# A change to a kernel

A Trainium2 kernel in raw Bass. Each change is traced through the code before it is run; then its result is given, and at the end why.

## The inputs

From the reference program:

~~~python
D_MODEL = 1024
BATCH = 1
SEQ = 256
DEPTH = 1
CHUNK = 64
Q_BLOCK = 128
DA_HEADS = 8
DA_HEAD_DIM = 64
SB_HEADS = 16
SB_HEAD_DIM = 64
DA_QK = DA_HEADS * DA_HEAD_DIM
DA_V = DA_HEADS * 2 * DA_HEAD_DIM
SB_W = SB_HEADS * SB_HEAD_DIM
IN_SIZES = (DA_QK, DA_QK, DA_QK, DA_QK, DA_V, SB_W, SB_W, SB_W, D_MODEL, D_MODEL)
IN_COLS = sum(IN_SIZES)
N_EXPERTS = 32
TOP_K = 4
D_EXPERT = D_MODEL
SWIGLU_LIMIT = 7.0
SWIGLU_ALPHA = 1.702
EXPERT_BLOCK = 256
EPS = 1e-6
kernel_name = "hybrid_diffattn_stickbreak_moe_adaln"
_drawn_inputs = setup_inputs
def setup_inputs(seed: int = 0) -> dict:
    key = jax.random.key(seed)
    ks = jax.random.split(key, 24)
    f32 = jnp.float32
    D, E, F = D_MODEL, N_EXPERTS, D_EXPERT
    nrm = lambda k, shape, s: jax.random.normal(k, shape, f32) * s
    return {
        "x": nrm(ks[0], (BATCH, SEQ, D), 1.0),
        "c": nrm(ks[1], (BATCH, D), 1.0),
        "w_ada": nrm(ks[2], (DEPTH, D, 6 * D), 0.5 * D ** -0.5),
        "b_ada": nrm(ks[3], (DEPTH, 6 * D), 0.02),
        "norm1_g": 1.0 + nrm(ks[4], (DEPTH, D), 0.02),
        "w_in": nrm(ks[5], (DEPTH, D, IN_COLS), D ** -0.5),
        "lam_q1": nrm(ks[6], (DEPTH, DA_HEAD_DIM), 0.1),
        "lam_k1": nrm(ks[7], (DEPTH, DA_HEAD_DIM), 0.1),
        "lam_q2": nrm(ks[8], (DEPTH, DA_HEAD_DIM), 0.1),
        "lam_k2": nrm(ks[9], (DEPTH, DA_HEAD_DIM), 0.1),
        "subln_g": 1.0 + nrm(ks[10], (DEPTH, 2 * DA_HEAD_DIM), 0.02),
        "w_pa": nrm(ks[11], (DEPTH, DA_V, D), DA_V ** -0.5),
        "w_pb": nrm(ks[12], (DEPTH, SB_W, D), SB_W ** -0.5),
        "w_o": nrm(ks[13], (DEPTH, D, D), D ** -0.5),
        "norm2_g": 1.0 + nrm(ks[14], (DEPTH, D), 0.02),
        "router_w": nrm(ks[15], (DEPTH, D, E), D ** -0.5),
        "router_b": nrm(ks[16], (DEPTH, E), 0.01),
        "w_gu": nrm(ks[17], (DEPTH, E, D, 2 * F), D ** -0.5),
        "b_gu": nrm(ks[18], (DEPTH, E, 2 * F), 0.02),
        "w_down": nrm(ks[19], (DEPTH, E, F, D), F ** -0.5),
        "b_down": nrm(ks[20], (DEPTH, E, D), 0.02),
        "final_g": 1.0 + nrm(ks[21], (D,), 0.02),
    }
def setup_inputs(seed=0):
    import zlib
    import numpy as np
    out = dict(_drawn_inputs(seed))
    spreads = {}
    factors = {'norm1_g': 3.512,
     'lam_q1': 4.032,
     'lam_k2': 8.0,
     'subln_g': 10.862,
     'b_gu': 8.0,
     'b_down': 34.804,
     'final_g': 20.578,
     'norm2_g': 3.26,
     'router_b': 4.493}
    for name, (base, spread) in spreads.items():
        noise = np.random.default_rng([zlib.crc32(name.encode()), seed]).standard_normal(out[name].shape)
        drawn = base * np.exp(spread * noise) if base else spread * noise
        out[name] = __import__('jax').numpy.asarray(drawn.astype(out[name].dtype))
    for name, factor in factors.items():
        out[name] = (out[name] * factor).astype(out[name].dtype)
    return out
~~~

## The kernel

This version passes the check below. Parts that the changes do not touch are left out, as marked.

~~~python
import math
from contextlib import ExitStack
import concourse.bass as bass
import numpy as np
from concourse import mybir
F32 = mybir.dt.float32
I32 = mybir.dt.int32
ALU = mybir.AluOpType
ACT = mybir.ActivationFunctionType
AX = mybir.AxisListType
P = 128
D = 1024
T = 256
KT = D // P
TT = T // P
DH = 64
DAH, SBH = 8, 16
CHUNKMASK = 64
NE, TOPK = 32, 4
# ... lines 20 to 23 left out
CW = 512
ADA_1, ADA = 4, 12
ADA_COLS = 2048
ADA_PARTS = 3
GROUPS = ([("in", g) for g in range(4)]
# ... lines 29 to 36 left out
R_C, R_N1, R_N2, R_ADA, R_SUB, R_LQ, R_LK, R_END = 0, 8, 16, 24, 72, 73, 74, 75
M_SH1, M_SC1, M_G1, M_SH2, M_SC2, M_G2 = (8 * n for n in range(6))
class Order:
    def __init__(self, engine, sem):
        self.engine, self.sem, self.base, self.steps = engine, sem, 0, 0
    def then(self, instruction):
        instruction.then_inc(self.sem, 1)
        self.steps += 1
        self.engine.wait_ge(self.sem, self.base + self.steps)
    def start_at(self, base):
        self.base, self.steps = base, 0
def build(nc, x, c, w_ada, b_ada, norm1_g, w_in, lam_q1, lam_k1, lam_q2, lam_k2, subln_g, w_pa, w_pb, w_o,
          norm2_g, router_w, router_b, w_gu, b_gu, w_down, b_down, final_g, out):
    ctx = ExitStack()
    with ctx:
        def sb(name, shape, dt=F32):
            return ctx.enter_context(nc.sbuf_tensor(name, shape, dt))
        def sem(name):
            return ctx.enter_context(nc.semaphore(name))
        gu_ring = sb("gu_ring", [P, 16, 2048])
        down_ring = sb("down_ring", [P, 4, 2048])
        qkT = down_ring[:, :, :].rearrange("p s n -> p (s n)").rearrange("p (i b t) -> p i b t", i=2, b=16)
        v_sb = gu_ring[:, 8:10, :].rearrange("p i (t n) -> p i t n", t=TT)
# ... lines 60 to 72 stand in the diff
        at = [0]
        def part(n):
            at[0] += n
# ... lines 76 to 79 left out
        rows = scratch[:, at[0]:at[0] + CW]
# ... lines 81 to 93 left out
        x_raw, g_raw, u_raw, y_sb, g2b = part(512), part(512), part(512), part(512), part(512)
# ... lines 95 to 98 left out
        ident = sb("ident", [P, P])
        ones = sb("ones", [P, P])
        before = sb("before", [P, P])
# ... lines 102 to 106 left out
        vec = sb("vec", [P, R_END])
        bgu = sb("bgu", [P, NE, 16])
# ... lines 109 to 118 left out
        rw_sb = sb("rw_sb", [P, KT, NE])
        rb_sb = sb("rb_sb", [1, NE])
# ... lines 121 to 125 left out
        over = sb("over", [NE, 4])
        passes_f = sb("passes_f", [1, 2, NE])
        passes = sb("passes", [1, 2, NE], I32)
# ... lines 129 to 141 stand in the diff
        bdown_in = sem("bdown_in")
        fg_in = sem("fg_in")
        out_done = sem("out_done")
        filled = sem("filled")
# ... lines 146 to 148 left out
        sigmoid_ready = sem("sigmoid_ready")
        gu_used = sem("gu_used")
        down_used = sem("down_used")
# ... lines 152 to 157 stand in the diff
        sq_done = sem("sq_done")
        ms_ready = sem("ms_ready")
# ... lines 160 to 188 left out
        mixed_done = sem("mixed_done")
# ... lines 190 to 211 left out
        takenT_done = sem("takenT_done")
# ... lines 213 to 215 left out
        gT_done = sem("gT_done")
        uT_done = sem("uT_done")
# ... lines 218 to 229 left out
        f_takenT = sem("f_takenT")
# ... lines 231 to 233 left out
        f_guT_done = sem("f_guT_done")
# ... lines 235 to 253 left out
        def wait_group(eng, group, h):
            chunk = 2 * group + h
            eng.wait_ge(slot_in[group_slots(group)[h]], (chunk // 8 + 1) * 16)
        USES = [7] * 4 + [8] * 4 + [0] * 8
        def ada_chunk(kt):
            return down_ring[:, kt, :] if kt < 4 else gu_ring[:, 7 + kt, :]
        def further_passes(eng, expert, one_pass):
            count = eng.value_load(passes[0:1, 0, bass.ds(expert, 1)], min_val=0, max_val=BLOCKS - 1)
            with eng.If(count > 0):
                before_it = eng.value_load(passes[0:1, 1, bass.ds(expert, 1)], min_val=0, max_val=T * TOPK // CAP)
# ... lines 264 to 278 left out
        def _(sp):
            for rows_, src in ((slice(R_C, R_N1), c[0, :].rearrange("(r f) -> r f", f=P)),
                               (slice(R_N1, R_N2), norm1_g[0, :].rearrange("(r f) -> r f", f=P)),
                               (slice(R_N2, R_ADA), norm2_g[0, :].rearrange("(r f) -> r f", f=P)),
# ... lines 283 to 315 stand in the diff
                        kt, cols = 2 * (g % 4) + h, slice(g // 4 * ADA_COLS, (g // 4 + 1) * ADA_COLS)
                        sp.dma_start(gu_ring[:, slot, :], w_ada[0, kt * P:(kt + 1) * P, cols]).then_inc(slot_in[slot], 16)
# ... lines 318 to 346 stand in the diff
                load_item_gu(n * 2 + 1, 1)
                load_item_down(n * 2)
# ... lines 349 to 353 left out
            with sp.Fori(TOGETHER // 2 + 1, PAIRS) as n:
# ... lines 355 to 357 left out
            sp.wait_ge(taken_done, NE + 1)
            sp.dma_start(fgb, final_g.partition_broadcast(P)).then_inc(fg_in, 16)
            for tt in range(TT):
                sp.wait_ge(out_ready, tt + 1)
                sp.dma_start(out[0, tt * P:(tt + 1) * P, :], xres[:, tt, :]).then_inc(out_done, 16)
            sp.wait_ge(out_done, 16 * TT)
        @block.gpsimd
        def _(pool):
# ... lines 366 to 371 left out
            tri(ident[:], 1.0, ALU.not_equal, 0, -1, 1).then_inc(consts, 1)
# ... lines 373 to 387 left out
            for pair in range(SBH // 2 + 1):
                for h in (2 * pair - 2, 2 * pair - 1) if pair else ():
                    pool.wait_ge(sbw_ready, h + 1)
                    causal(sb_a[:, h % 3, :]).then_inc(sbw_masked, 1)
                for h in (2 * pair, 2 * pair + 1) if pair < SBH // 2 else ():
# ... lines 393 to 395 left out
        def _(act):
            own = Order(act, act_own)
            A = nc.scalar.activation
            for row, a, b in ((R_LQ, lam_q1, lam_q2), (R_LK, lam_k1, lam_k2)):
# ... lines 400 to 405 stand in the diff
                  accum_out=stat[:, tt:tt + 1]).then_inc(sq_done, 1)
            act.wait_ge(ms_ready, 1)
# ... lines 408 to 411 left out
            def copy_rows(part_):
                if part_ == 0:
                    act.wait_ge(ada_first, 1)
                else:
                    act.wait_ge(filled, 2 * (POS["ada", 4 * part_ + 3] + 1))
                    act.wait_ge(cols_done, part_)
                A(rows, bank[5][:, :], ACT.Copy).then_inc(rows_ready, 1)
# ... lines 419 to 424 left out
            def empty(g, h, turn):
                act.wait_ge(filled, 2 * POS["in", g] + h + 1)
                branch, n = g // 6, g % 6
                src, scale = bank[turn % 2][:, :], 1.0
# ... lines 429 to 436 left out
                A(dst, src, ACT.Copy, scale=scale).then_inc(emptied, 1)
            def differential(s):
# ... lines 439 to 446 left out
                if s >= 2:
# ... lines 448 to 451 left out
                    A(da_wT[:, h % 2, :], bank[6][:, 0:384], ACT.Copy).then_inc(wT_ready, 1)
# ... lines 453 to 472 left out
            for s in range(24):
                if s % 2 == 1 and s < 16:
                    empty(12 + s // 4, (s // 2) % 2, turn_gate(s // 2))
                elif s % 2 == 1:
                    half, h = (s - 16) // 4, (s // 2) % 2
                    act.wait_ge(filled, 2 * POS["pa", half] + h + 1)
# ... lines 479 to 496 left out
                if s == SBH + 2:
                    act.wait_ge(emptied, EMPTIED_HT + turn_gate(7) + 1)
                    for i in range(2):
                        A(gateT[:, i, :, :], gateT[:, i, :, :], ACT.Sigmoid).then_inc(sigmoid_ready, 1)
            act.wait_ge(g2b_done, 1)
            A(g2b, bank[TURN_G2B % 2][:, :], ACT.Copy).then_inc(emptied, 1)
            for tt in range(TT):
# ... lines 504 to 507 left out
                A(xn[:, tt, :], xres[:, tt, :], ACT.Square, accum_out=stat[:, tt:tt + 1]).then_inc(sq_done, 1)
# ... lines 509 to 516 left out
            def copy_taken(item):
                act.wait_ge(taken_done, item + 1)
                A(x_raw, bank[4][:, :], ACT.Copy).then_inc(xraw_ready, 1)
            def expert(item):
                act.wait_ge(g_done, item + 1)
                A(g_raw, bank[0][:, :], ACT.Copy).then_inc(raw_ready, 1)
                act.wait_ge(gu_used, item * 8 + 8)
                A(u_raw, bank[1][:, :], ACT.Copy).then_inc(raw_ready, 1)
# ... lines 525 to 528 left out
            def further(b, k):
                act.wait_ge(f_taken, k + 1)
                A(x_raw, bank[4][:, :], ACT.Copy).then_inc(f_xraw, 1)
                act.wait_ge(f_gu_done, k + 1)
                A(g_raw, bank[0][:, :], ACT.Copy)
                A(u_raw, bank[1][:, :], ACT.Copy).then_inc(f_raw, 1)
# ... lines 535 to 543 left out
            with act.Fori(0, NE) as n:
                further_passes(act, n, further)
                expert(n)
            A(small[:, 0:1], stat[:, 4:5], ACT.Sqrt)
            for tt in range(TT):
                act.wait_ge(given_added, NE * 4 + 2 * tt + 2)
                A(xn[:, 1, :] if tt else scratch[:, 0:D], xres[:, tt, :], ACT.Square, accum_out=stat[:, tt:tt + 1]
# ... lines 551 to 554 left out
        def _(dve):
# ... lines 556 to 561 left out
                own.then(V.reciprocal(stat[:, 6:8], stat[:, 4:6]))
            dve.wait_ge(vecT_done, 1)
            V.tensor_copy(vec[:], bank[7][:, 0:R_END]).then_inc(vec_ready, 1)
            dve.wait_ge(vec_ready, 1)
# ... lines 566 to 573 stand in the diff
            dve.wait_ge(lam_exp, 2)
            own.then(V.tensor_tensor(lam[:, 2:3], lam[:, 1:2], lam[:, 0:1], ALU.subtract))
            own.then(V.tensor_scalar(lam[:, 2:3], lam[:, 2:3], -LAM_INIT, None, ALU.add))
# ... lines 577 to 579 left out
            own.then(V.memset(dist[0:64, 128 + 192:384], FAR))
            dve.wait_ge(cols_done, 1)
            own.then(V.tensor_tensor(mod[:, 0:16], bank[7][:, 0:16], vec[:, R_ADA:R_ADA + 16], ALU.add))
# ... lines 583 to 591 stand in the diff
                    b = s % 2
                    for m in range(2):
                        dve.wait_ge(scores_done, 2 * s + m + 1)
# ... lines 595 to 654 left out
            for pair in range(SBH // 2 + 2):
                if pair < SBH // 2:
                    if pair:
                        dve.wait_ge(splus_ready, 2 * pair)
# ... lines 659 to 662 left out
                if pair == SBH // 2:
                    dve.wait_ge(filled, 2 * POS["in", 15] + 2)
# ... lines 665 to 667 left out
                if pair >= 2:
                    dve.wait_ge(sbpv_done, 2 * pair - 2)
                    V.tensor_copy(obT[:, pair - 2, :], bank[6 + pair % 2][:, 0:T]).then_inc(obT_ready, 1)
# ... lines 671 to 674 left out
            dve.wait_ge(router_in, 32)
# ... lines 676 to 678 left out
            V.tensor_tensor(rw_sb[:], rw_sb[:], over_experts(a2[:, :]), ALU.mult).then_inc(rw_ready, 1)
# ... lines 680 to 686 left out
            for n in range(4):
                blk = slice(2 * n, 2 * n + 2)
                dst = mergedT[:, blk, :].rearrange("p k t -> p (k t)")
                dve.wait_ge(filled, 2 * POS["pb", 0] + n + 1)
# ... lines 691 to 714 left out
            def add_mixed(n):
                tt, cols = n // 2, slice((n % 2) * 512, (n % 2 + 1) * 512)
                dve.wait_ge(mixed_done, n + 1)
# ... lines 718 to 720 left out
                V.tensor_tensor(xres[:, tt, cols], xres[:, tt, cols], tmp[:, n % 2, :], ALU.add).then_inc(x1_ready, 1)
# ... lines 722 to 764 left out
            def take(item):
                dve.wait_ge(takenT_done, item + 1)
                own.then(V.tensor_tensor(xT, blocks(6), wide(a2[:, :]), ALU.mult))
                V.tensor_tensor(xT, xT, wide(mod[:, M_SH2:M_SH2 + 8]), ALU.add).then_inc(xTe_ready, 1)
# ... lines 769 to 779 left out
            def add_given(item):
                for n in range(4):
                    tt, half = n // 2, n % 2
                    cols = slice(half * 512, (half + 1) * 512)
                    dve.wait_ge(given_done, item * 4 + (n + 5))
                    V.tensor_tensor(xres[:, tt, cols], xres[:, tt, cols], bank[4 + n][:, :], ALU.add
                                    ).then_inc(given_added, 1)
            def expert(item):
                bias = bgu[:, bass.ds(item, 1), :].rearrange("p e r -> p (e r)")
                dve.wait_ge(back_ready, item + 1)
                for tt in range(TT):
                    for a in range(2):
                        last = V.tensor_scalar(gated[:, tt, a, :], iota[:], r1[:, tt, bass.ds(item, 1)],
                                               gates[:, tt, bass.ds(item, 1)], ALU.is_equal, ALU.mult)
# ... lines 794 to 798 left out
                dve.wait_ge(gT_done, item + 1)
# ... lines 800 to 804 left out
                dve.wait_ge(uT_done, item + 1)
                own.then(V.tensor_tensor(u_sb, blocks(3), wide(bias[:, 8:16]), ALU.add))
# ... lines 807 to 813 stand in the diff
            def further(expert, b, k):
                f = further_own
                dve.wait_ge(f_mark, k + 1)
                f.start_at(k * FURTHER)
                bias = bgu[:, bass.ds(expert, 1), :].rearrange("p e r -> p (e r)")
                for tt in range(TT):
                    last = V.tensor_scalar(onehot[:, tt, :], iota[:], float(CAP * b), r1[:, tt, bass.ds(expert, 1)],
# ... lines 821 to 825 left out
                dve.wait_ge(back_ready, expert + 1)
                for tt in range(TT):
                    for a in range(2):
                        last = V.tensor_scalar(gated[:, tt, a, :], onehot[:, tt, :], gates[:, tt, bass.ds(expert, 1)],
# ... lines 830 to 833 left out
                dve.wait_ge(f_takenT, k + 1)
                f.then(V.tensor_tensor(f_xT, blocks(6), wide(a2[:, :]), ALU.mult))
                V.tensor_tensor(f_xT, f_xT, wide(mod[:, M_SH2:M_SH2 + 8]), ALU.add).then_inc(f_xT_ready, 1)
                dve.wait_ge(f_guT_done, k + 1)
# ... lines 838 to 848 left out
                for n in range(4):
                    tt, half = n // 2, n % 2
                    cols = slice(half * 512, (half + 1) * 512)
                    dve.wait_ge(f_given, k * 4 + (n + 1))
                    V.tensor_tensor(xres[:, tt, cols], xres[:, tt, cols], bank[4 + n][:, :], ALU.add).then_inc(f_added, 1)
# ... lines 854 to 859 left out
            with dve.Fori(0, NE) as n:
                own.start_at(n * PER + start)
                further_passes(dve, n, lambda b, k: further(n, b, k))
                expert(n)
# ... lines 864 to 866 left out
            for tt in range(TT):
# ... lines 868 to 873 left out
                V.scalar_tensor_tensor(xres[:, tt, :], xres[:, tt, :], stat[:, 6 + tt:7 + tt], fgb,
                                       op0=ALU.mult, op1=ALU.mult).then_inc(out_ready, 1)
        @block.tensor
        def _(pe):
            M = nc.tensor.matmul
# ... lines 879 to 884 stand in the diff
                         start=True, stop=True)
            last.then_inc(lam_done, 1)
            pe.wait_ge(xn_ready, 2)
            for kt in range(KT):
                for tt in range(TT):
                    last = nc.tensor.transpose(bank[kt // 2][:, (kt % 2) * T + tt * P:(kt % 2) * T + (tt + 1) * P],
                                               xn[:, tt, kt * P:(kt + 1) * P], ident[:])
                if kt % 2:
                    last.then_inc(xT_done, 1)
            def ada_products(kt, chunk):
                for q in range(4):
                    last = M(bank[5][32 * q:32 * q + 32, :], c_cols[:, kt, :], chunk[:, q * CW:(q + 1) * CW],
                             start=kt == 0, stop=kt == KT - 1, skip_group_check=True)
                return last
            def ada_rows(g):
# ... lines 900 to 902 left out
                for h in range(2):
                    wait_group(pe, group, h)
                    last = ada_products(2 * (g % 4) + h, gu_ring[:, group_slots(group)[h], :])
# ... lines 906 to 914 stand in the diff
            for kt in range(KT):
                pe.wait_ge(ada_in[kt], 16)
# ... lines 917 to 922 left out
            def project(g, h, b, turn):
# ... lines 924 to 930 left out
                if g in VALUES:
                    for kt in range(KT) if b == 0 else ():
                        last = M(dst[:, :], hT[:, kt, h * P:(h + 1) * P], group_chunk(group, kt // 4)[:, kt % 4, :],
                                 start=kt == 0, stop=kt == KT - 1)
                        if kt == KT - 1:
                            last.then_inc(filled, 1)
                    return
                cols = slice((2 * h + b) * P, (2 * h + b + 1) * P)
# ... lines 939 to 943 left out
                if b:
                    last.then_inc(filled, 1)
            def differential(s):
                if s < DAH:
                    part, blk = slice(64 * (s % 2), 64 * (s % 2) + 64), s // 2
                    if s >= 1:
                        pe.wait_ge(scores_ready, 2 * s)
                    for m in range(2):
# ... lines 952 to 955 left out
                        M(dst[:, 128:384], q[:, P:T], k, start=True, stop=True).then_inc(scores_done, 1)
                if 2 <= s < DAH + 2:
# ... lines 958 to 961 left out
                    for n in range(3):
                        last = nc.tensor.transpose(bank[6][:, n * P:(n + 1) * P], da_w[:, h % 2, n * P:(n + 1) * P], ident[:])
                    last.then_inc(wT_done, 1)
                if s >= 3:
# ... lines 966 to 969 left out
                    dst, wt = bank[4], da_wT[:, h % 2, :]
                    cols = slice(h * P, (h + 1) * P)
                    M(dst[:, 0:128], wt[:, 0:P], v_sb[:, 0, 0, cols], start=True, stop=True)
                    M(dst[:, 128:256], wt[:, P:2 * P], v_sb[:, 0, 0, cols], start=True, stop=False)
                    M(dst[:, 128:256], wt[:, 2 * P:3 * P], v_sb[:, 0, 1, cols], start=False, stop=True).then_inc(pv_done, 1)
            for g in range(12):
# ... lines 976 to 982 left out
                        ada_columns(1)
                if g >= ADA_1:
# ... lines 985 to 994 stand in the diff
                    pe.wait_ge(scores_ready, 2 * DAH)
                if pair == 1:
                    pe.wait_ge(pv_read, DAH)
                    pe.wait_ge(rows_ready, ADA_PARTS)
                if pair >= 2:
                    pe.wait_ge(sbw_ready, 2 * pair - 2)
                for n in range(2):
                    for i in range(2):
                        h, part = 2 * pair + i, slice(64 * i, 64 * i + 64)
                        q, k = qkT[part, 1, pair, :], qkT[part, 1, 8 + pair, :]
                        z = bank[2 + h % 4]
                        if n == 0:
                            M(z[:, 0:256], k[:, 0:P], q, start=True, stop=False, skip_group_check=True)
                        else:
                            M(z[:, 256:384], k[:, P:T], q[:, P:T], start=False, stop=False, skip_group_check=True
                              ).then_inc(z_done, 1)
            def heads_log(pair):
                for h in (2 * pair, 2 * pair + 1):
                    z, l = bank[2 + h % 4], sb_l[:, h % 3, :]
                    pe.wait_ge(splus_masked, h + 1)
                    M(z[:, 0:384], neg_tri, l, start=False, stop=False, skip_group_check=True)
                    M(z[:, 128:256], neg_ones, l[:, 256:384], start=False, stop=True, skip_group_check=True
                      ).then_inc(logw_done, 1)
            def heads_values(pair):
                pe.wait_ge(sbw_masked, 2 * pair + 2)
# ... lines 1020 to 1023 left out
                if pair >= 2:
                    pe.wait_ge(obT_ready, pair - 1)
                for n in range(2):
                    for i in range(2):
                        h = 2 * pair + i
                        dst = bank[6 + pair % 2][64 * i:64 * i + 64, :]
                        a, cols = sb_a[:, h % 3, :], slice(h * DH, (h + 1) * DH)
# ... lines 1031 to 1036 left out
            def stick_breaking(s):
                pair = s // 2
# ... lines 1039 to 1045 left out
            def branch_block(group, h, b, src, dst):
# ... lines 1047 to 1049 left out
                if b:
                    last.then_inc(filled, 1)
# ... lines 1052 to 1080 left out
            for half in range(2):
# ... lines 1082 to 1084 left out
                for n in range(4):
                    branch_block(group, n // 2, n % 2, obT, bank[2 + 2 * half + n // 2])
                if half == 0:
                    pe.wait_ge(diag_ready, 2 * KT)
                    dst = take_turn(TURN_G2B)
                    for a in range(2):
                        last = M(dst[64 * a:64 * a + 64, :], ones[:, 0:64],
# ... lines 1092 to 1095 left out
                    M(dst[:, 0:KT * NE], ones[:], shifted.rearrange("p k e -> p (k e)"), start=True, stop=True)
                    M(dst[:, KT * NE:(KT + 1) * NE], ones[0:1, :], rb_sb[:], start=True, stop=True).then_inc(shift_done, 1)
            def mix(tt, half, kts):
                dst = bank[(0, 1, 6, 7)[2 * tt + half]]
                for kt in kts:
                    last = M(dst[:, :], mergedT[:, kt, tt * P:(tt + 1) * P],
                             group_chunk(POS["o", half], kt // 4)[:, kt % 4, :], start=kt == 0, stop=kt == KT - 1,
                             skip_group_check=True)
                return last
# ... lines 1105 to 1112 stand in the diff
                pe.wait_ge(x1T_high, tt + 1)
                for kt in range(KT):
                    last = M(bank[4 + tt][:, 0:NE], x1T[:, kt, tt * P:(tt + 1) * P], rw_sb[:, kt, :], start=kt == 0,
# ... lines 1116 to 1124 left out
            last.then_inc(mixed_done, 1)
            pe.wait_ge(shift_ready, 1)
            mix(0, 1, range(KT)).then_inc(mixed_done, 1)
            mix(1, 0, range(KT)).then_inc(mixed_done, 1)
            for half in range(2):
                transpose_x1(0, half, 2)
            mix(1, 1, range(4)).then_inc(filled, 2)
            logits(0)
            transpose_x1(1, 0, 0)
            mix(1, 1, range(4, KT)).then_inc(mixed_done, 1)
# ... lines 1135 to 1137 left out
            M(bank[1][:, 0:NE], before[:], sel[:, 0, :], start=True, stop=True)
            M(bank[1][:, NE:2 * NE], ones[:], sel[:, 0, :], start=True, stop=False)
            M(bank[1][:, NE:2 * NE], before[:], sel[:, 1, :], start=False, stop=True).then_inc(rank_done, 1)
            def take(item, tiles=range(TT)):
                pe.wait_ge(onehot_ready, item + 1)
                for tt in tiles:
                    for a in range(2):
                        last = M(bank[4][64 * a:64 * a + 64, :], onehot[:, tt, :], xn[:, tt, a * 512:(a + 1) * 512],
# ... lines 1146 to 1163 stand in the diff
                    last = nc.tensor.transpose(bank[5][:, tt * P:(tt + 1) * P],
                                               gated[:, tt, :, :].rearrange("p a s -> p (a s)"), ident[:])
                last.then_inc(back_done, 1)
            def give(item):
                pe.wait_ge(y_ready, item + 2)
                pe.wait_ge(back_ready, item + 2)
                for n in range(4):
                    tt, a = n // 2, n % 2
                    rows_ = slice(64 * a, 64 * a + 64)
                    M(bank[4 + n][:, :], back[rows_, tt * P:(tt + 1) * P], y_sb[rows_, :], start=True, stop=True
                      ).then_inc(given_done, 1)
            def expert(item, half, fills):
                pe.wait_ge(xTe_ready, item + 1)
                def gate_up(kt, parts):
                    for f in parts:
                        a = f % 2
                        last = M(bank[f // 2][64 * a:64 * a + 64, :], xT[:, kt % 4, kt // 4, :],
                                 gu_ring[:, 8 * half + kt, f * 512:(f + 1) * 512],
                                 start=kt == 0, stop=kt == KT - 1, skip_group_check=True)
                    if f == 3:
                        last.then_inc(gu_used, 1)
# ... lines 1185 to 1191 stand in the diff
                        gate_up(kt, (0, 1))
                    if kt == 1:
# ... lines 1194 to 1217 stand in the diff
                pe.wait_ge(y_ready, expert + 1)
                pe.wait_ge(back_ready, expert + 1)
                pe.wait_ge(f_onehot, k + 1)
                for tt in range(TT):
                    for a in range(2):
                        last = M(bank[4][64 * a:64 * a + 64, :], onehot[:, tt, :], xn[:, tt, a * 512:(a + 1) * 512],
# ... lines 1224 to 1233 stand in the diff
                                 gu_ring[:, 8 * half + kt, f * 512:(f + 1) * 512],
# ... lines 1235 to 1242 stand in the diff
                                               gated[:, tt, :, :].rearrange("p a s -> p (a s)"), ident[:])
# ... lines 1244 to 1251 stand in the diff
                                 start=kt == 0, stop=kt == KT - 1, skip_group_check=True)
                last.then_inc(f_down_done, 1)
                pe.wait_ge(f_back_ready, k + 1)
                pe.wait_ge(f_y_ready, k + 1)
                for n in range(4):
                    tt, a = n // 2, n % 2
                    rows_ = slice(64 * a, 64 * a + 64)
                    M(bank[4 + n][:, :], f_back[rows_, tt * P:(tt + 1) * P], f_y[rows_, :], start=True, stop=True
                      ).then_inc(f_given, 1)
                pe.wait_ge(f_added, k * 4 + 4)
                nc.tensor.transpose(bank[2][:, 0:P], ident[:], ident[:])
            for tt in range(TT):
                last = M(bank[2][0:NE, 0:1], sel[:, tt, :], ones[:, 0:1], start=tt == 0, stop=tt == TT - 1)
# ... lines 1265 to 1267 left out
            M(bank[3][0:1, 0:NE], over[:, 3:4], ident[0:NE, 0:NE], start=True, stop=True)
            M(bank[3][0:1, NE:2 * NE], over[:, 3:4], before[0:NE, 0:NE], start=True, stop=True).then_inc(passes_done, 1)
# ... lines 1270 to 1291 left out
~~~

## The check

Each version is built for the chip and then run in the instruction-level simulator with its race detector on. The run must end, and the outputs must be finite and agree with the reference within bounds. A version can fail by a data race, a semaphore race, a deadlock, NaN or inf, wrong values, a read of memory that it has not written, or a refusal by the build. The simulator fills memory that was never written with NaN and refuses most reads of bytes that still belong to an earlier tile.

## Change 1, to the kernel above

~~~diff
--- before.py
+++ after.py
@@ -60,13 +60,13 @@
         hT = gu_ring[:, 10, :].rearrange("p (k t) -> p k t", k=KT)
         g1b = gu_ring[:, 10, 0:D]
         g1diag = gu_ring[:, 10, D:2 * D].rearrange("p (k n) -> p k n", k=KT)
-        gateT = gu_ring[:, 11:13, :].rearrange("p i (k t) -> p i k t", k=KT)
-        oaT = gu_ring[:, 13, :].rearrange("p (k t) -> p k t", k=KT)
-        obT = gu_ring[:, 14, :].rearrange("p (k t) -> p k t", k=KT)
-        da_w = gu_ring[:, 14, 0:768].rearrange("p (b n) -> p b n", b=2)
-        da_wT = gu_ring[:, 14, 768:1536].rearrange("p (b n) -> p b n", b=2)
-        mergedT = gu_ring[:, 15, :].rearrange("p (k t) -> p k t", k=KT)
-        oa = gu_ring[:, 15, :].rearrange("p (t n) -> p t n", t=TT)
+        gateT = gu_ring[:, 12:14, :].rearrange("p i (k t) -> p i k t", k=KT)
+        oaT = gu_ring[:, 14, :].rearrange("p (k t) -> p k t", k=KT)
+        obT = gu_ring[:, 15, :].rearrange("p (k t) -> p k t", k=KT)
+        da_w = gu_ring[:, 15, 0:768].rearrange("p (b n) -> p b n", b=2)
+        da_wT = gu_ring[:, 15, 768:1536].rearrange("p (b n) -> p b n", b=2)
+        mergedT = gu_ring[:, 11, :].rearrange("p (k t) -> p k t", k=KT)
+        oa = gu_ring[:, 11, :].rearrange("p (t n) -> p t n", t=TT)
         xres = sb("xres", [P, TT, D])
         xn = sb("xn", [P, TT, D])
         scratch = sb("scratch", [P, 5120])
@@ -129,13 +129,15 @@
         small = sb("small", [P, 8])
         first_of = ident[:, 0:P:32]
         vt = xn[0:R_END, 0, 0:P]
+        vt_pairs = xn[0:12, 1, 0:2 * P]
         fgb = xn[:, 0, :]
-        bgu_rows = gu_ring[:, 15, 0:512].rearrange("p (a f) -> p a f", a=2)
+        bgu_rows = gu_ring[:, 11, 0:512]
         bank = [ctx.enter_context(nc.psum_tensor(f"bank{n}", [P, 512], F32)) for n in range(8)]
         slot_in = [sem(f"slot_in{n}") for n in range(16)]
-        down_in = [sem(f"down_in{n}") for n in range(4)]
+        down_in = [sem(f"down_in{n}") for n in range(2)]
         ada_in = [sem(f"ada_in{n}") for n in range(KT)]
         small_in = sem("small_in")
+        pairs_in = sem("pairs_in")
         bgu_in = sem("bgu_in")
         x_in = sem("x_in")
         router_in = sem("router_in")
@@ -152,6 +154,7 @@
         consts = sem("consts")
         pool_own = sem("pool_own")
         vecT_done = sem("vecT_done")
+        pairsT_done = sem("pairsT_done")
         vec_ready = sem("vec_ready")
         lam_done = sem("lam_done")
         lam_exp = sem("lam_exp")
@@ -283,33 +286,34 @@
                                (slice(R_ADA, R_SUB), b_ada[0, :].rearrange("(r f) -> r f", f=P)),
                                (slice(R_SUB, R_LQ), subln_g[0:1, :])):
                 sp.dma_start(xn[rows_, 0, 0:P], src).then_inc(small_in, 16)
-            def load_gu(expert, half, kt):
-                sp.dma_start(gu_ring[:, 8 * half + kt, :],
-                             w_gu[0, bass.ds(expert, 1), kt * P:(kt + 1) * P, :].rearrange("a p n -> p (a n)")
-                             ).then_inc(slot_in[8 * half + kt], 16)
-            def load_down(expert, j):
-                sp.dma_start(down_ring[:, j, :], w_down[0, bass.ds(expert, 1), j * 2 * P:(j + 1) * 2 * P, :]
-                             .rearrange("a (p k) n -> p (a k n)", k=2)).then_inc(down_in[j], 16)
+            def load_gu(expert, half, j):
+                first = 8 * half + 2 * j
+                sp.dma_start(gu_ring[:, first:first + 2, :].rearrange("p r n -> p (r n)"),
+                             w_gu[0, bass.ds(expert, 1), j * 2 * P:(j + 1) * 2 * P, :]
+                             .rearrange("a (p r) n -> p (a r n)", r=2)).then_inc(slot_in[first], 16)
+            def load_down(expert, a):
+                sp.dma_start(down_ring[:, 2 * a:2 * a + 2, :].rearrange("p s n -> p (s n)"),
+                             w_down[0, bass.ds(expert, 1), a * 4 * P:(a + 1) * 4 * P, :]
+                             .rearrange("a (p r) n -> p (a r n)", r=4)).then_inc(down_in[a], 16)
             for kt in range(KT):
                 sp.dma_start(ada_chunk(kt), w_ada[0, kt * P:(kt + 1) * P, 0:ADA_COLS]).then_inc(ada_in[kt], 16)
             weights = {"in": w_in, "pa": w_pa, "pb": w_pb, "o": w_o}
             for n, (w, g) in enumerate(GROUPS):
-                if n == 4:
-                    sp.dma_start(bgu_rows, b_gu[0, :, :].rearrange("e (r f) -> (e r) f", f=2 * P)
-                                  .rearrange("(a p) f -> p a f", p=P)).then_inc(bgu_in, 16)
-                    sp.dma_start(rw_sb[:], router_w[0, :, :].rearrange("(k p) e -> p k e", p=P)).then_inc(router_in, 16)
-                    sp.dma_start(rb_sb[:], router_b[0:1, :]).then_inc(router_in, 16)
                 if n == len(GROUPS) - 1:
                     sp.wait_ge(sbpv_done, SBH)
                     for half in range(2):
                         sp.dma_start(y_sb[64 * half:64 * half + NE, :], b_down[0, :, half * 512:(half + 1) * 512]
                                      ).then_inc(bdown_in, 16)
-                    for j in range(4):
-                        load_down(0, j)
-                    for kt in range(2):
-                        load_gu(1, 1, kt)
+                    for a in range(2):
+                        load_down(0, a)
+                    load_gu(1, 1, 0)
                 if n >= 4:
                     sp.wait_ge(filled, 2 * (n - 3))
+                if n == 4:
+                    sp.dma_start(bgu_rows, b_gu[0, :, :].rearrange("e (x f) -> (e x) f", f=4 * P)).then_inc(bgu_in, 16)
+                    sp.dma_start(rw_sb[:].rearrange("p (j r) e -> p j (r e)", r=2),
+                                 router_w[0, :, :].rearrange("(j p r) e -> p j (r e)", p=P, r=2)).then_inc(router_in, 16)
+                    sp.dma_start(rb_sb[:], router_b[0:1, :]).then_inc(router_in, 16)
                 for h in range(2):
                     slot = group_slots(n)[h]
                     if w == "ada":
@@ -318,29 +322,27 @@
                     else:
                         sp.dma_start(group_chunk(n, h), weights[w][0, h * 512:(h + 1) * 512, g * CW:(g + 1) * CW]
                                      .rearrange("(k p) n -> p k n", p=P)).then_inc(slot_in[slot], 16)
-            for kt in range(KT):
-                if kt == 4:
+            for j in range(4):
+                if j == 2:
                     sp.wait_ge(merged_ready, 4)
-                    for k in range(3, 7):
-                        load_gu(1, 1, k)
-                if kt % 2 == 0:
-                    if kt < 6:
-                        sp.wait_ge(filled, 2 * (len(GROUPS) - 3 + kt // 2))
-                    else:
-                        sp.wait_ge(mixed_done, 4)
-                load_gu(0, 0, kt)
+                    for pair in (2, 3):
+                        load_gu(1, 1, pair)
+                if j < 3:
+                    sp.wait_ge(filled, 2 * (len(GROUPS) - 3 + j))
+                else:
+                    sp.wait_ge(mixed_done, 4)
+                load_gu(0, 0, j)
             sp.wait_ge(x1_ready, 4)
             sp.wait_ge(g2b_done, 1)
-            for kt in (2, 7):
-                load_gu(1, 1, kt)
+            load_gu(1, 1, 1)
             def load_item_gu(item, half):
-                for kt in range(KT):
-                    sp.wait_ge(gu_used, item * 8 + (kt - 15))
-                    load_gu(item, half, kt)
+                for j in range(4):
+                    sp.wait_ge(gu_used, item * 8 + (2 * j - 14))
+                    load_gu(item, half, j)
             def load_item_down(item):
-                for j in range(4):
-                    sp.wait_ge(down_used, item * 4 + (j - 3))
-                    load_down(item, j)
+                for a in range(2):
+                    sp.wait_ge(down_used, item * 2 + (a - 1))
+                    load_down(item, a)
             load_item_gu(2, 0)
             load_item_down(1)
             with sp.Fori(1, TOGETHER // 2) as n:
@@ -400,6 +402,9 @@
                 act.dma_start(xn[row:row + 1, 0, 0:DH], a[0:1, :]).then_inc(small_in, 16)
                 act.dma_start(xn[row:row + 1, 0, DH:P], b[0:1, :]).then_inc(small_in, 16)
             act.dma_start(xres[:, :, :], x[0, :, :].rearrange("(t p) n -> p t n", p=P)).then_inc(x_in, 16)
+            act.dma_start(vt_pairs[0:4, :], norm2_g[0, :].rearrange("(r f) -> r f", f=2 * P)).then_inc(pairs_in, 16)
+            act.dma_start(vt_pairs[4:12, :], b_ada[0, M_SH2 * P:M_G2 * P].rearrange("(r f) -> r f", f=2 * P)
+                          ).then_inc(pairs_in, 16)
             act.wait_ge(x_in, 16)
             for tt in range(TT):
                 A(hT[:, 4 * tt:4 * tt + 4, :], xres[:, tt, :].rearrange("p (k t) -> p k t", k=4), ACT.Square,
@@ -566,8 +571,14 @@
             V.tensor_tensor(lam[:, 3:4], vec[:, R_LQ:R_LQ + 1], vec[:, R_LK:R_LK + 1], ALU.mult).then_inc(vec_ready, 1)
             V.tensor_scalar(nsub[:], vec[:, R_SUB:R_SUB + 1], 1.0 - LAM_INIT, None, ALU.mult).then_inc(vec_ready, 1)
             V.tensor_copy(c_cols, vec[:, R_C:R_C + KT].unsqueeze(2).to_broadcast([P, KT, 32])).then_inc(vec_ready, 1)
+            dve.wait_ge(pairsT_done, 1)
+            by_pairs = bank[7][:, P:P + 24].rearrange("p (r n) -> p r n", r=2)
+            V.tensor_copy(vec[:, R_N2:R_N2 + KT].rearrange("p (j r) -> p r j", r=2), by_pairs[:, :, 0:4])
+            own.then(V.tensor_copy(vec[:, R_ADA + M_SH2:R_ADA + M_G2].rearrange("p (j r) -> p r j", r=2),
+                                   by_pairs[:, :, 4:12]))
             root_mean(1, 1)
             dve.wait_ge(vecT_done, 1)
+            dve.wait_ge(pairsT_done, 1)
             for tt in range(TT):
                 V.tensor_scalar(xn[:, tt, :], xres[:, tt, :], stat[:, 6 + tt:7 + tt], None, ALU.mult
                                 ).then_inc(xn_ready, 1)
@@ -583,9 +594,8 @@
             V.scalar_tensor_tensor(a1[:], mod[:, M_SC1:M_SC1 + 8], 1.0, vec[:, R_N1:R_N1 + 8],
                                    op0=ALU.add, op1=ALU.mult).then_inc(mod_ready, 1)
             dve.wait_ge(bgu_done, 1)
-            for a in range(2):
-                V.tensor_copy(bgu[:, a * NE // 2:(a + 1) * NE // 2, :].rearrange("p e (r i) -> p i (e r)", i=2),
-                              bank[6][:, a * 256:(a + 1) * 256].rearrange("p (i n) -> p i n", i=2)).then_inc(vec_ready, 1)
+            V.tensor_copy(bgu[:].rearrange("p e (x j) -> p j e x", j=4),
+                          bank[6][:, :].rearrange("p (j e x) -> p j e x", j=4, x=4)).then_inc(vec_ready, 1)
             SPAN = [slice(0, 128), slice(128, 384)]
             for s in range(DAH + 3):
                 if s < DAH:
@@ -807,7 +817,7 @@
                 own.then(V.tensor_scalar(u_sb, u_sb, LIMIT, -LIMIT, ALU.min, ALU.max))
                 V.scalar_tensor_tensor(act_sb, u_sb, 1.0, sig, op0=ALU.add, op1=ALU.mult).then_inc(act_ready, 1)
                 take(item + 1)
-                dve.wait_ge(down_used, item * 4 + 4)
+                dve.wait_ge(down_used, item * 2 + 2)
                 V.tensor_tensor(y_sb, bank[7][:, :], g2b, ALU.mult).then_inc(y_ready, 1)
             further_own = Order(dve, f_own)
             FURTHER = 1 + 3 + 1 + 1 + 1 + 1 + 1
@@ -879,6 +889,10 @@
             pe.wait_ge(consts, 2)
             pe.wait_ge(small_in, 9 * 16)
             nc.tensor.transpose(bank[7][:, 0:R_END], vt, ident[0:R_END, 0:R_END]).then_inc(vecT_done, 1)
+            pe.wait_ge(pairs_in, 32)
+            for r in range(2):
+                last = nc.tensor.transpose(bank[7][:, P + 12 * r:P + 12 * r + 12], vt_pairs[:, r:2 * P:2], ident[0:12, 0:12])
+            last.then_inc(pairsT_done, 1)
             pe.wait_ge(vec_ready, 2)
             for n in range(2):
                 last = M(bank[(7, 4)[n]][:, 256:257], ones[64 * n:64 * n + 64, :], lam[64 * n:64 * n + 64, 3:4],
@@ -906,9 +920,13 @@
                 last.then_inc(filled, 2)
             def ada_columns(part_):
                 pe.wait_ge(rows_ready, part_ + 1)
-                for blk in range(4):
-                    cols = slice(16 * part_ + blk, 16 * part_ + blk + 13, 4)
-                    last = M(bank[7][:, cols], rows[:, blk * P:(blk + 1) * P], first_of, start=True, stop=True)
+                for q in (0, 2):
+                    in_pairs = 4 * part_ + q in (M_SH2 // 4, M_SC2 // 4)
+                    for blk in range(4):
+                        cols = slice(16 * part_ + 4 * q + blk, 16 * part_ + 4 * q + blk + 5, 4)
+                        first = 2 * P * (blk // 2) + blk % 2
+                        block_rows = rows[:, first:first + 2 * P - 1:2] if in_pairs else rows[:, blk * P:(blk + 1) * P]
+                        last = M(bank[7][:, cols], block_rows, first_of[:, q:q + 2], start=True, stop=True)
                 last.then_inc(cols_done, 1)
             pe.wait_ge(vec_ready, 4)
             pe.wait_ge(lam_exp, 2)
@@ -985,10 +1003,8 @@
                     ada_rows(g)
                 if g == 3:
                     pe.wait_ge(bgu_in, 16)
-                    for a in range(2):
-                        for i in range(2):
-                            last = nc.tensor.transpose(bank[6][:, (2 * a + i) * P:(2 * a + i + 1) * P],
-                                                       bgu_rows[:, a, i:2 * P:2], ident[:])
+                    for n in range(4):
+                        last = nc.tensor.transpose(bank[6][:, n * P:(n + 1) * P], bgu_rows[:, n:4 * P:4], ident[:])
                     last.then_inc(bgu_done, 1)
             def heads_z(pair):
                 if pair == 0:
@@ -1105,8 +1121,9 @@
             def transpose_x1(tt, half, b):
                 pe.wait_ge(x1_ready, 2 * tt + half + 1)
                 for n in range(4):
+                    first = half * 512 + (n // 2) * 2 * P + n % 2
                     last = nc.tensor.transpose(bank[b + half][:, n * P:(n + 1) * P],
-                                               xres[:, tt, (4 * half + n) * P:(4 * half + n + 1) * P], ident[:])
+                                               xres[:, tt, first:first + 2 * P - 1:2], ident[:])
                 last.then_inc(xT_done, 1)
             def logits(tt):
                 pe.wait_ge(x1T_low, tt + 1)
@@ -1146,18 +1163,18 @@
                                  start=tt == 0, stop=tt == TT - 1, skip_group_check=True)
                 if tiles[-1] == TT - 1:
                     last.then_inc(taken_done, 1)
-            def transposes(b, src):
-                for j in range(4):
-                    last = nc.tensor.transpose(bank[b][:, j * P:(j + 1) * P], src[:, j * P:(j + 1) * P], ident[:])
-                return last
-            def transposes_by_rows(b, src):
+            def transposes_by_pairs(b, src):
                 for j in range(4):
                     first = (j // 2) * 2 * P + j % 2
                     last = nc.tensor.transpose(bank[b][:, j * P:(j + 1) * P], src[:, first:first + 2 * P - 1:2], ident[:])
                 return last
+            def transposes_by_fours(b, src):
+                for j in range(4):
+                    last = nc.tensor.transpose(bank[b][:, j * P:(j + 1) * P], src[:, j:4 * P:4], ident[:])
+                return last
             def take_transposed(item):
                 pe.wait_ge(xraw_ready, item + 1)
-                transposes(6, x_raw).then_inc(takenT_done, 1)
+                transposes_by_pairs(6, x_raw).then_inc(takenT_done, 1)
             def way_back(item):
                 pe.wait_ge(gated_ready, item + 2)
                 for tt in range(TT):
@@ -1185,7 +1202,8 @@
                     elif kt == KT - 1:
                         last.then_inc(g_done, 1)
                 for kt in range(KT):
-                    pe.wait_ge(slot_in[8 * half + kt], fills * 16 + 16 * USES[8 * half + kt])
+                    if kt % 2 == 0:
+                        pe.wait_ge(slot_in[8 * half + kt], fills * 16 + 16 * USES[8 * half + kt])
                     if kt < KT - 2:
                         gate_up(kt, range(4))
                     else:
@@ -1194,24 +1212,24 @@
                         give(item - 1)
                 gate_up(KT - 2, (2, 3))
                 pe.wait_ge(raw_ready, item * 2 + 1)
-                transposes_by_rows(2, g_raw).then_inc(gT_done, 1)
+                transposes_by_fours(2, g_raw).then_inc(gT_done, 1)
                 gate_up(KT - 1, (2, 3))
                 pe.wait_ge(given_added, item * 4 + 4)
                 way_back(item)
                 take(item + 1, (0,))
                 pe.wait_ge(raw_ready, item * 2 + 2)
-                transposes_by_rows(3, u_raw).then_inc(uT_done, 1)
+                transposes_by_fours(3, u_raw).then_inc(uT_done, 1)
                 take(item + 1, (1,))
                 take_transposed(item + 1)
                 pe.wait_ge(act_ready, item + 1)
                 for kt in range(KT):
-                    if kt % 2 == 0:
-                        pe.wait_ge(down_in[kt // 2], item * 16 + 16)
+                    if kt % 4 == 0:
+                        pe.wait_ge(down_in[kt // 4], item * 16 + 16)
                     for a in range(2):
                         last = M(bank[7][64 * a:64 * a + 64, :], act_sb[:, kt % 4, kt // 4, :],
                                  down_ring[:, kt // 2, (kt % 2) * D + a * 512:(kt % 2) * D + (a + 1) * 512],
                                  start=kt == 0, stop=kt == KT - 1, skip_group_check=True)
-                    if kt % 2 == 1:
+                    if kt % 4 == 3:
                         last.then_inc(down_used, 1)
             def further(expert, half, fills, k):
                 pe.wait_ge(xTe_ready, expert + 1)
@@ -1224,10 +1242,11 @@
                                  start=tt == 0, stop=tt == TT - 1, skip_group_check=True)
                 last.then_inc(f_taken, 1)
                 pe.wait_ge(f_xraw, k + 1)
-                transposes(6, x_raw).then_inc(f_takenT, 1)
+                transposes_by_pairs(6, x_raw).then_inc(f_takenT, 1)
                 pe.wait_ge(f_xT_ready, k + 1)
                 for kt in range(KT):
-                    pe.wait_ge(slot_in[8 * half + kt], fills * 16 + 16 * USES[8 * half + kt])
+                    if kt % 2 == 0:
+                        pe.wait_ge(slot_in[8 * half + kt], fills * 16 + 16 * USES[8 * half + kt])
                     for f in range(4):
                         a = f % 2
                         last = M(bank[f // 2][64 * a:64 * a + 64, :], f_xT[:, kt % 4, kt // 4, :],
@@ -1235,8 +1254,8 @@
                                  start=kt == 0, stop=kt == KT - 1, skip_group_check=True)
                 last.then_inc(f_gu_done, 1)
                 pe.wait_ge(f_raw, k + 1)
-                transposes_by_rows(2, g_raw)
-                transposes_by_rows(3, u_raw).then_inc(f_guT_done, 1)
+                transposes_by_fours(2, g_raw)
+                transposes_by_fours(3, u_raw).then_inc(f_guT_done, 1)
                 pe.wait_ge(f_gated, k + 1)
                 for tt in range(TT):
                     last = nc.tensor.transpose(bank[5][:, tt * P:(tt + 1) * P],
@@ -1244,8 +1263,8 @@
                 last.then_inc(f_back_done, 1)
                 pe.wait_ge(f_act, k + 1)
                 for kt in range(KT):
-                    if kt % 2 == 0:
-                        pe.wait_ge(down_in[kt // 2], expert * 16 + 16)
+                    if kt % 4 == 0:
+                        pe.wait_ge(down_in[kt // 4], expert * 16 + 16)
                     for a in range(2):
                         last = M(bank[7][64 * a:64 * a + 64, :], act_sb[:, kt % 4, kt // 4, :],
                                  down_ring[:, kt // 2, (kt % 2) * D + a * 512:(kt % 2) * D + (a + 1) * 512],
~~~

### Trace

1. The hunks, in order.
- Slots in `gu_ring`: `gateT` 12–13, `oaT` 14, `obT`/`da_w`/`da_wT` 15, `mergedT`/`oa` 11.
- New `vt_pairs = xn[0:12, 1, 0:256]`; `bgu_rows` moves to slot 11; `down_in` shrinks to 2; new `pairs_in`.
- New `pairsT_done`.
- SP: `load_gu` fills two slots, `load_down` two slots; the bias and router loads move behind the `filled` wait.
- SP: expert loads by pairs; new `gu_used` and `down_used` counts.
- ACT: two DMAs into `vt_pairs`.
- DVE: two copies from `bank[7][:, 128:152]` into `vec`; a wait on `pairsT_done`.
- DVE: one `bgu` copy from bank 6 replaces two.
- DVE: the `down_used` wait becomes `item * 2 + 2`.
- PE: two transposes into bank 7.
- PE: `ada_columns`, the bias transposes and `transpose_x1` take strided rows.
- PE: transposes by pairs and by fours; waits on even slots and on `down_in[kt // 4]`, in `expert` and `further`.

2. Gate/up layout. Slot kt = 2J+r, partition p holds row 256J+2p+r. `transposes_by_pairs` block j of half a gives feature 512a+256(j//2)+2p+j%2. With kt = 4a+j, J = 2a+j//2 and r = j%2, so the two agree. The slice `first:first + 255:2` has 128 elements; for first = 257 the last is 511, inside the 512 columns.

3. Down layout. `load_down` puts row 512a+4p+r at flat offset (4a+r)·1024. PE reads offset kt·1024 with `act_sb[:, kt % 4, kt // 4, :]`. `transposes_by_fours` block j gives feature 512a+4p+j. These match. For the bias, bank 6 column 128j+4e+x holds `b_gu[e, 512x+4p+j]`, and it is copied to `bgu[p, e, 4x+j]`. The definition of `wide` is left out.

4. Modulation layout. `in_pairs` holds for 4·part+q equal to 6 or 8, that is columns 24–31 (`M_SH2`) and 32–39 (`M_SC2`). `cols` has two entries, matching `first_of[:, q:q + 2]`. `vec` column 2j+r receives `by_pairs[:, r, j]`, feature 256j+2p+r. `rw_sb` and `transpose_x1` use the same order. No index fault appears.

5. Counts.
- Slot 2j+1 of item−2 is freed at (item−2)·8+2j+2 = item·8+2j−14, as written. Item 2: 2, 4, 6, 8. Item 31, j = 3: 240.
- `down_used` now rises twice per item, at kt 3 and 7. Item 1 waits for 1 and 2. DVE waits for 2 at item 0 and 64 at item 31.
- `slot_in[even]` still gets 16 per expert load, so `fills * 16 + 16 * USES[...]` stays right, and that one DMA also covers the odd slot.
- `vec_ready` now totals 5 instead of 6. The printed waits are 1, 2 and 4. Whether a wait for 6 exists is in lines left out.

6. Moved slots.
- Pair 0 (slots 8, 9, `v_sb`) follows `sp.wait_ge(sbpv_done, SBH)`.
- Pairs 2 and 3 (slots 12–15: `gateT`, `oaT`, `obT`) follow `merged_ready` 4.
- Pair 1 (slot 10 `g1b`, slot 11 `mergedT`) follows `mixed_done` 4, `x1_ready` 4 and `g2b_done`, so the `mix` reads of `mergedT` are over.
- Slot 11 is also `ada_chunk(4)`. Can the `bgu_rows` DMA overwrite it early? It now sits after `sp.wait_ge(filled, 2)`. The `ada_in` loop stands before `for g in range(12)` on PE, and the Trainium skill, page "TensorE: Matmul & The Clock Gate", states that matmuls start and end in program order. That wait closes it.

7. `vt_pairs`. ACT's two DMAs write rows 0–3 and 4–11, all 256 columns, and raise `pairs_in` to 32. PE waits for the full 32 before reading. DVE overwrites `xn[:, 1, :]` only after `dve.wait_ge(pairsT_done, 1)`. The printed `Square` writes `hT`, not `xn`. The writes into `vec` follow `dve.wait_ge(vec_ready, 1)`, and they touch columns 16–23 and 48–63, apart from the columns 0–7 and 72–74 that the neighbouring instructions read. SBUF is clean here.

8. Bank 7, first overlap. PE runs `transpose(bank[7][:, 0:R_END], ...).then_inc(vecT_done, 1)`, then `pe.wait_ge(pairs_in, 32)`, then two transposes into `bank[7][:, 128:140]` and `[:, 140:152]` on all 128 partitions. DVE runs `dve.wait_ge(vecT_done, 1)` and then `V.tensor_copy(vec[:], bank[7][:, 0:R_END])`. Does anything separate this read from the new writes? `pairs_in` counts only ACT's DMAs. `pe.wait_ge(vec_ready, 2)` stands after the new transposes. DVE's first wait on `pairsT_done` stands after the copy. Both sides are released by `vecT_done`, and if `pairs_in` is already 32 they start together. The columns differ, 0–74 against 128–151. The Trainium skill, page "PSUM — Partial Sum Buffer", states that two engines on the same bank and quadrant collide even at different columns. In the passing code, PE's next write to bank 7 came behind `vec_ready` 2, which follows the copy. The new transposes lack that guard: a PE write and a DVE read share bank 7 in every quadrant, unordered.

9. Bank 7, second overlap. After `pe.wait_ge(vec_ready, 2)`, PE writes `bank[7][:, 256:257]`. `vec_ready` reaches 2 with the `lam[:, 3:4]` product. DVE reads `by_pairs` from bank 7 three instructions later, waiting only on `pairsT_done`, which PE raised before that matmul. Neither copy raises a semaphore that PE waits on first, and DVE does not wait on `lam_done`. This is a second unordered pair on the same bank. The ScalarE read of that column is in lines left out.

10. Later uses of bank 7. `ada_columns` comes after `pe.wait_ge(xn_ready, 2)`. DVE raises `xn_ready` after the `own.then(...)` on the second `by_pairs` copy, on a first-in first-out queue, so these writes are ordered behind the reads.

11. Legality. Each new copy has one fp32 PSUM input and an SBUF output on DVE. The `bgu` copy has three free dims, with partitions from dim 0. The transposes are fp32 with a unit-step PSUM output; `ident[0:12, 0:12]` matches 12 partitions. The DMAs keep partitions in dim 0 and have contiguous last dims: 16 KiB for the weights, 256 bytes for the router. No SBUF is added, and the semaphore count is unchanged (two removed, two added). The printed lines show no ground for a refusal.

12. Weighing. Layouts, slot reuse and the printed counts close. Steps 8 and 9 find accesses by two engines to bank 7 with no ordering semaphore on any schedule. Step 8 lies in the first instructions of PE and DVE, ahead of any later count such as the reduced `vec_ready`. The columns are disjoint, so the failure depends on the conflict being judged per bank, which the check lists among data races. The forecast is a PSUM bank conflict on bank 7 between the pair transposes and the copy into `vec`.

Verdict before the run: it fails with a data race (chance of passing: 17 in 100).

### Result

The version failed with a data race.

~~~text
PsumBankConflict: PSUM bank conflict (core 0): PE WRITE(bank7) and the earlier DVE READ(bank7) both use PSUM bank 7, partitions 0-31, and nothing orders them: the earlier instruction is DVE instruction #1 and engine PE is only synchronized with DVE instructions through #0.
Prior Instruction I-976 : DVE TensorCopy wait:S[vecT_done]>=1 out=[dt.float32@vec_set:[[75, 128], [1, 75]]] in=[dt.float32@bank7_set:[[512, 128], [1, 75]]]  update:S[vec_ready]++1
Current Instruction I-2011 :  PE Matmult wait:S[pairs_in]>=32 out=[dt.float32@bank7_set+128:[[512, 128], [1, 12]]] in=[dt.float32@ident_set:[[128, 12], [1, 12]], dt.float32@xn_set+1024:[[2048, 12], [2, 128]]] start_tensor_calc=True stop_tensor_calc=True is_transpose=True tile_size=(32, 128) tile_position=(0, 0) 
~~~

## Trying a fix

Step 8 found it: I-2011, the first pair transpose, waits only for `pairs_in`, while I-976, DVE's `vec` copy, reads bank 7. A wait on `vec_ready` 1 orders them. Step 9's second overlap needs the `by_pairs` copies ahead of `vec_ready` 2.

~~~diff
--- before.py
+++ after.py
@@ -569,7 +569,4 @@
             V.tensor_copy(vec[:], bank[7][:, 0:R_END]).then_inc(vec_ready, 1)
             dve.wait_ge(vec_ready, 1)
-            V.tensor_tensor(lam[:, 3:4], vec[:, R_LQ:R_LQ + 1], vec[:, R_LK:R_LK + 1], ALU.mult).then_inc(vec_ready, 1)
-            V.tensor_scalar(nsub[:], vec[:, R_SUB:R_SUB + 1], 1.0 - LAM_INIT, None, ALU.mult).then_inc(vec_ready, 1)
-            V.tensor_copy(c_cols, vec[:, R_C:R_C + KT].unsqueeze(2).to_broadcast([P, KT, 32])).then_inc(vec_ready, 1)
             dve.wait_ge(pairsT_done, 1)
             by_pairs = bank[7][:, P:P + 24].rearrange("p (r n) -> p r n", r=2)
@@ -577,4 +574,7 @@
             own.then(V.tensor_copy(vec[:, R_ADA + M_SH2:R_ADA + M_G2].rearrange("p (j r) -> p r j", r=2),
                                    by_pairs[:, :, 4:12]))
+            V.tensor_tensor(lam[:, 3:4], vec[:, R_LQ:R_LQ + 1], vec[:, R_LK:R_LK + 1], ALU.mult).then_inc(vec_ready, 1)
+            V.tensor_scalar(nsub[:], vec[:, R_SUB:R_SUB + 1], 1.0 - LAM_INIT, None, ALU.mult).then_inc(vec_ready, 1)
+            V.tensor_copy(c_cols, vec[:, R_C:R_C + KT].unsqueeze(2).to_broadcast([P, KT, 32])).then_inc(vec_ready, 1)
             root_mean(1, 1)
             dve.wait_ge(vecT_done, 1)
@@ -891,4 +891,5 @@
             nc.tensor.transpose(bank[7][:, 0:R_END], vt, ident[0:R_END, 0:R_END]).then_inc(vecT_done, 1)
             pe.wait_ge(pairs_in, 32)
+            pe.wait_ge(vec_ready, 1)
             for r in range(2):
                 last = nc.tensor.transpose(bank[7][:, P + 12 * r:P + 12 * r + 12], vt_pairs[:, r:2 * P:2], ident[0:12, 0:12])
~~~

The `vec` copy now precedes the pair transposes, and both `by_pairs` reads precede the `lam` product that raises `vec_ready` to 2, so PE's write at column 256 follows them. Neither wait closes a circle: `vec_ready` 1 needs only the first transpose. Counts and `own` steps keep their values. The remaining risk is a later fault hidden by this early stop, such as a left-out wait on the reduced `vec_ready` total or a moved slot. Chance of passing: 77 in 100.

The patched version passed the check.

The run confirms that the check passes with both edits in place; the patched version was not run on a chip. The patch cures the fault, since each of the two bank 7 pairs of steps 8 and 9 now has a semaphore between its two accesses. The second pair did not strictly need the move of the `by_pairs` copies: a PE wait, ahead of the matmul into column 256, for a count raised after those copies would order it as well. It gives up the overlap of the pair transposes with the `vec` copy, and the `lam`, `nsub` and `c_cols` instructions now wait for `pairsT_done`. The move of the `by_pairs` copies was not tested alone.

## Why change 1 failed

The rule that decides the case comes from the Trainium skill, page "PSUM — Partial Sum Buffer": two engines on one bank and 32-partition quadrant collide even at disjoint columns. Before the change, `pe.wait_ge(vec_ready, 2)` guarded PE's next write to bank 7.

A chip would meet the fault whenever the two accesses overlap in time: by that page it raises `PSUM_COLLISION`, and colliding reads mostly return wrong data (not run).

The trace in hindsight. Step 8 decided it, but its clause that both sides are released by `vecT_done` is false of PE: PE raises that semaphore, and its pair transposes wait only for `pairs_in`. Step 7's sentence on the printed `Square` holds only for the one after the new DMAs; two later ones write `xn`, and both stand behind `act.wait_ge(g2b_done, 1)`. Step 12 said that the check lists a conflict judged per bank among data races; the printed check names a data race without mentioning banks, and only the result shows that the conflict counts as one. Step 9's second fault, the `by_pairs` reads against the matmul into `bank[7][:, 256:257]`, was not reached by the failing run; the patched version removes it by reading `by_pairs` before `vec_ready` reaches 2. The patched version keeps the layouts, slot moves and counts, so its pass settles, in the simulator, the doubts about `wide` (step 3) and `vec_ready` falling from 6 to 5 (step 5). Step 6 rested on left-out lines for `filled` reaching 2 only after the `ada_in` matmuls, and for what `merged_ready` covers. Step 10 assumed that `xn_ready` starts at those increments, which the printed loop supports.

To carry over. When a change adds an access to a PSUM bank, read or write, list the accesses of the other engines to the same bank and quadrant, reads included, and find the semaphore, or chain of semaphores, that orders each pair, because disjoint columns give no protection. Check both directions: the new access must wait for the earlier ones, and the next access by another engine must wait for the new one.
